# A change to a kernel

A Trainium2 kernel in raw Bass for eight cores. Each change is traced through the code before it is run; then its result is given, and at the end why.

## The inputs

From the reference program:

~~~python
D_MODEL = 1024
BATCH = 8
SEQ = 2048
DEPTH = 4
D_MIX = D_MODEL
EPS = 1e-6
GLA_HEADS = 4
GLA_DV_TOTAL = D_MIX // 2
GLA_DK_TOTAL = GLA_DV_TOTAL // 2
GLA_DK = GLA_DK_TOTAL // GLA_HEADS
GLA_DV = GLA_DV_TOTAL // GLA_HEADS
GLA_LOW_RANK = 16
GLA_GATE_NORM = 16.0
GLA_CHUNK = 64
S5_WIDTH = D_MIX // 4
S5_GROUP = 16
S5_GROUPS = S5_WIDTH // S5_GROUP
S5_STATE = 64
S5_DT_MIN = 1e-3
S5_DT_MAX = 1e-1
RG_WIDTH = D_MIX // 4
RG_HEADS = 4
RG_HEAD_DIM = RG_WIDTH // RG_HEADS
RG_CONV = 4
RG_C = 8.0
D_FF = 2816
FFN_CONV = 3
IN_SIZES = (GLA_DK_TOTAL, GLA_DK_TOTAL, GLA_DV_TOTAL, GLA_DV_TOTAL, GLA_LOW_RANK, S5_WIDTH, RG_WIDTH, RG_WIDTH)
D_IN = 2 * GLA_DK_TOTAL + 2 * GLA_DV_TOTAL + GLA_LOW_RANK + S5_WIDTH + 2 * RG_WIDTH
def setup_inputs(seed: int = 0) -> dict:
    key = jax.random.key(seed)
    ks = jax.random.split(key, 32)
    f32 = jnp.float32
    L = DEPTH
    G, P = S5_GROUPS, S5_STATE
    def nrm(k, shape, scale):
        return scale * jax.random.normal(k, shape, f32)
    def gain(k, shape):
        return 1.0 + 0.02 * jax.random.normal(k, shape, f32)
    a0 = jax.random.uniform(ks[23], (L, RG_WIDTH), f32, 0.9, 0.999)
    return {
        "x": jax.random.normal(ks[0], (BATCH, SEQ, D_MODEL), f32),
        "attn_norm": gain(ks[1], (L, D_MODEL)),
        "w_in": nrm(ks[2], (L, D_MODEL, D_IN), D_MODEL ** -0.5),
        "gla_w_gk_up": nrm(ks[3], (L, GLA_LOW_RANK, GLA_DK_TOTAL), GLA_LOW_RANK ** -0.5),
        "gla_b_gk": nrm(ks[4], (L, GLA_DK_TOTAL), 0.1),
        "gla_norm": gain(ks[5], (L, GLA_DV)),
        "s5_lambda_re": -0.5 + nrm(ks[6], (L, G, P), 0.01),
        "s5_lambda_im": jnp.pi * jnp.arange(P, dtype=f32) + nrm(ks[7], (L, G, P), 0.01),
        "s5_log_dt": jax.random.uniform(ks[8], (L, G), f32, math.log(S5_DT_MIN), math.log(S5_DT_MAX)),
        "s5_b_re": nrm(ks[9], (L, G, P, S5_GROUP), (2 * S5_GROUP) ** -0.5),
        "s5_b_im": nrm(ks[10], (L, G, P, S5_GROUP), (2 * S5_GROUP) ** -0.5),
        "s5_c_re": nrm(ks[11], (L, G, S5_GROUP, P), (2 * P) ** -0.5),
        "s5_c_im": nrm(ks[12], (L, G, S5_GROUP, P), (2 * P) ** -0.5),
        "s5_d": nrm(ks[13], (L, S5_WIDTH), 1.0),
        "s5_w_glu": nrm(ks[14], (L, S5_WIDTH, S5_WIDTH), S5_WIDTH ** -0.5),
        "s5_b_glu": nrm(ks[15], (L, S5_WIDTH), 0.01),
        "s5_norm": gain(ks[16], (L, S5_WIDTH)),
        "rg_conv_w": nrm(ks[17], (L, RG_CONV, RG_WIDTH), RG_CONV ** -0.5),
        "rg_conv_b": nrm(ks[18], (L, RG_WIDTH), 0.01),
        "rg_w_a": nrm(ks[19], (L, RG_HEADS, RG_HEAD_DIM, RG_HEAD_DIM), RG_HEAD_DIM ** -0.5),
        "rg_b_a": nrm(ks[20], (L, RG_WIDTH), 0.01),
        "rg_w_x": nrm(ks[21], (L, RG_HEADS, RG_HEAD_DIM, RG_HEAD_DIM), RG_HEAD_DIM ** -0.5),
        "rg_b_x": nrm(ks[22], (L, RG_WIDTH), 0.01),
        "rg_lambda": jnp.log(a0) - jnp.log1p(-a0),
        "rg_norm": gain(ks[24], (L, RG_WIDTH)),
        "w_out": nrm(ks[25], (L, D_MIX, D_MODEL), D_MIX ** -0.5),
        "mlp_norm": gain(ks[26], (L, D_MODEL)),
        "w_up": nrm(ks[27], (L, D_MODEL, 2 * D_FF), D_MODEL ** -0.5),
        "mlp_conv_w": nrm(ks[28], (L, FFN_CONV, D_FF), FFN_CONV ** -0.5),
        "mlp_conv_b": nrm(ks[29], (L, D_FF), 0.01),
        "w_down": nrm(ks[30], (L, D_FF, D_MODEL), D_FF ** -0.5),
        "final_norm": gain(ks[31], (D_MODEL,)),
    }
~~~

## The kernel

This version passes the check below. Parts that the changes do not touch are left out, as marked.

~~~python
import contextlib
import math
import numpy as np
import concourse.bass as bass
import concourse.mybir as mybir
from concourse.bass_utils import run_bass_kernel_spmd
F32 = mybir.dt.float32
BF16 = mybir.dt.bfloat16
I32 = mybir.dt.int32
ALU = mybir.AluOpType
AF = mybir.ActivationFunctionType
DEPTH = 4
NT = 2048
TB = 512
NBB = 4
DM = 1024
DFF = 2816
NJ = 22
EPS = 1e-6
PI = math.pi
# ... lines 21 to 28 left out
class Steps:
    def __init__(self, handle, names):
        self.h = handle
        self.place = {n: i for i, n in enumerate(names)}
        assert len(self.place) == len(names)
        self.per = len(names)
        self.n = 0
    def at(self, blk, name):
        return blk * self.per + self.place[name] + 1
    def end(self, blk):
        return (blk + 1) * self.per
    def did(self, ins, blk, name):
        assert self.n + 1 == self.at(blk, name), (self.n, blk, name)
        ins.then_inc(self.h, 1)
        self.n += 1
class Loads:
    def __init__(self, handle):
# ... lines 46 to 51 stand in the diff
    LAST0 = NBLK - NBB
    def dram(name, shape, dt=F32, kind="ExternalInput"):
        return nc.dram_tensor(name, shape, dt, kind=kind).ap()
    x_d = dram("x", [DM, NT])
    out_d = dram("out", [DM, NT], kind="ExternalOutput")
    xs_d = nc.dram_tensor("xs", [DM, NT], F32).ap()
    cc_d = dram("cc", [128, NCC])
    id_d = dram("idm", [128, 128])
    seg_d = dram("seg", [128, TB])
    pl_d = dram("pl", [DEPTH, 128, NPL])
    pz_d = dram("pz", [DEPTH, 128, NPS])
    win_d = dram("w_in", [DEPTH, 14, 128, 8, 128])
    wgl_d = dram("w_gl", [DEPTH, 128, 8, 16])
    wv_d = dram("w_v", [DEPTH, 128, 8, 512])
# ... lines 66 to 71 stand in the diff
    wglu_d = dram("wglu", [DEPTH, 256, 256])
    cur = [16512]
    SB_TOP = 229376
    def alloc(name, shape, dt, at=None):
        size = int(np.prod(shape[1:])) * (4 if dt in (F32, I32) else 2)
        off = ((cur[0] if at is None else at) + 31) // 32 * 32
        assert off + size <= SB_TOP, (name, shape, off, size, off + size - SB_TOP)
        t = nc.alloc_sbuf_tensor_at(name, list(shape), dt, offset=off)
        if at is None:
            cur[0] = off + size
        return t, off + size
    def A_(name, shape, dt):
        return alloc(name, shape, dt)[0]
    xb = [A_("xb%d" % i, [128, 8, TB], F32) for i in range(3)]
    AM = A_("AM", [128, 8, TB], BF16)
    AF_ = A_("AF", [128, 8, TB], BF16)
    interm = A_("interm", [128, NJ, TB], BF16)
    upw = [A_("upw%d" % i, [128, 8, 256], BF16) for i in range(3)]
    wdn0 = cur[0]
    wdn = [A_("wdn%d" % i, [128, NJ, 128], BF16) for i in range(2)]
    wv, wv_end = alloc("wv", [128, 8, 512], BF16, at=wdn0)
    assert wv_end <= cur[0]
    wct = [A_("wct%d" % i, [128, 8, 128], BF16) for i in range(4)]
    qkg0 = cur[0]
    qT = A_("qT", [128, 2, TB], BF16)
    kT = A_("kT", [128, 2, TB], BF16)
    gT = A_("gT", [128, 4, TB], BF16)
# ... lines 99 to 113 left out
    U = A_("U", [128, 2, 2, 128], F32)
# ... lines 115 to 144 left out
    identb = A_("identb", [128, 128], BF16)
    onesb = A_("onesb", [128, 128], BF16)
    segb = A_("segb", [128, TB], BF16)
# ... lines 148 to 150 left out
    wgk = A_("wgk_sb", [128, 256], BF16)
    rgw = A_("rgw", [128, 2, 2, 64], BF16)
    wglu = A_("wglu_sb", [128, 2, 256], BF16)
# ... lines 154 to 165 left out
    def SA(name, shape, dt=F32):
# ... lines 167 to 185 left out
    def sem(name):
        return st.enter_context(nc.semaphore(name))
    K8 = range(8)
    INT = ['u0', 'u1', 'x0', 'x1', 'r0', 'r1', 'q0', 'q1', 'k0', 'k1', 'v0', 'v1', 'v2', 'v3', 'g0', 'g1', 'g2', 'g3', 'gl']
    IN_AT = {0: (0, 1), 1: (2, 3), 3: (4, 5), 4: (6, 7), 5: (8, 9), 6: (10, 11), 7: (12, 13), 8: (14, 15), 9: (16, 17), 10: (18,)}
    IN_ACT = ['u0', 'x0', 'r0', 'r1', 'q0', 'k0', 'v0', 'v2', 'g0', 'g1', 'g2', 'g3', 'gl']
    IN_DVE = ['u1', 'x1', 'q1', 'k1', 'v1', 'v3', 'g0', 'g1', 'g2', 'g3']
    nm_act = Steps(sem("nm_act"), [*K8, 'ln', 'ex'])
    nm_pe = Steps(sem("nm_pe"), ['s'])
    nm_dve = Steps(sem("nm_dve"), list(K8))
    ip_pe = Steps(sem("ip_pe"), INT)
    ip_act = Steps(sem("ip_act"), IN_ACT)
    ip_dve = Steps(sem("ip_dve"), IN_DVE)
    rg_pool = Steps(sem("rg_pool"), ['hist', ('hl', 0), ('hl', 1)])
    rg_act = Steps(sem("rg_act"), [(s, k) for k in range(2) for s in ('xcb', 'tr', 'ti', 'ea', 'e2', 'ln', 'ex')]
                   + [('sq', 0), ('sq', 1), 'nln', 'nex'])
    rg_dve = Steps(sem("rg_dve"), [('c%d' % i, 0) for i in range(4)] + [('min', 0), ('m1', 0)] + [('c%d' % i, 1) for i in range(4)]
                   + [('m2', 0), ('scan', 0), ('mul', 0), ('min', 1), ('m1', 1), ('m2', 1), ('scan', 1), ('mul', 1), ('n', 0), ('n', 1)])
    rg_pe = Steps(sem("rg_pe"), [('gr', 0), ('gi', 0), ('gr', 1), ('gi', 1), 'n'])
    s5_dve = Steps(sem("s5_dve"), ['a0', 'a1', 'a2', 'a3', 'a4', 'a5', *[(s, pr) for pr in K8 for s in 'ri'],
                                   'o0', 'o1', 'o2', 'o3', 'o4', 'o5', ('y', 0), ('y', 1), ('gl', 0), ('gl', 1), ('n', 0), ('n', 1)])
    s5_act = Steps(sem("s5_act"), [('gelu', 0), ('gelu', 1), ('th', 0), ('th', 1), ('sq', 0), ('sq', 1), 'ln', 'ex'])
    s5_pe = Steps(sem("s5_pe"), [*[('h', a) for a in range(4)], ('y', 0), ('y', 1), ('glu', 0), ('glu', 1), 'n'])
    s5_pool = Steps(sem("s5_pool"), ['p0', 'p1', 'p2', 'p3', 'cr', 'ci', 's0', ('c', 0), ('c', 1)])
    ga_act = Steps(sem("ga_act"), ['e0', 'e1', 'l0', 'l1', 'r', 'eq0', 'eq1', 'ek0', 'ek1', 'kt0',
                                   *[x for p in range(2) for x in [('V', p, n) for n in K8] + [('sq', 2 * p), ('sq', 2 * p + 1),
                                     ('ln', 2 * p), ('ln', 2 * p + 1), ('ex', 2 * p), ('ex', 2 * p + 1)]]])
    ga_dve = Steps(sem("ga_dve"), ['sc0', 'sc1', 'gm', 'cy', 'gd', 're', 'D0', 'D1', 'q0', 'q1', 'k0', 'k1', 'kt1',
                                   *[x for p in range(2) for x in [('m', 2 * p), ('m', 2 * p + 1)] + [('U', p, n) for n in K8]
                                     + [('stt', 2 * p), ('stt', 2 * p + 1), ('mul', 2 * p), ('mul', 2 * p + 1)]]])
    ga_pe = Steps(sem("ga_pe"), ['gk0', 'gk1', 'tr0', 'tr1', *[x for p in range(2) for x in
                  [('sc', 2 * p), ('sc', 2 * p + 1), ('kv', p), ('O', 2 * p), ('O', 2 * p + 1), ('ss', 2 * p), ('ss', 2 * p + 1)]]])
    op_pe = Steps(sem("op_pe"), list(K8))
    op_dve = Steps(sem("op_dve"), list(K8))
    ff_pe = Steps(sem("ff_pe"), [(s, j) for j in range(NJ) for s in 'ug'] + [('d', i) for i in K8])
    ff_act = Steps(sem("ff_act"), [x for j in range(NJ) for x in ([('gelu', j - 1)] if j else []) + [('c', j), ('i', j)]] + [('gelu', NJ - 1)])
    ff_dve = Steps(sem("ff_dve"), [x for j in range(NJ) for x in ([('tt', j - 1)] if j else []) + [('s1', j), ('s2', j)]] + [('tt', NJ - 1)])
    ff_pool = Steps(sem("ff_pool"), [x for j in range(NJ) for x in ([('cy', j - 1)] if j else []) + [('h', j)]] + [('cy', NJ - 1)])
    fd_dve = Steps(sem("fd_dve"), list(K8))
    cst_dve = Steps(sem("cst_dve"), ['ones', 'eps0', 'eps1', 'eps2', 'hpi', 'ln8', 'lnh', 'kt', 'e5', 's0'])
    su_dve = Steps(sem("su_dve"), ['g0', 'g1', 'g2', 'g3', 'k1', 'k2', 'nb', 'ha', 'hx', 'hg', 'tA', 'clip9', 'w8', 'ang', 'clipT',
                                   'abs9', 'absT', 'B', 'E5r', 'E5', 'Wr', 'W'])
    su_chain = Steps(sem("su_chain"), [0])
    su_act = Steps(sem("su_act"), ['e', 'l', 'dt', 'eA', 'mag', 'sn9', 'snT', 'cs9', 'csT', *[('KT', a) for a in range(4)],
# ... lines 230 to 241 stand in the diff
    rows_by_s = lambda ap: ap.rearrange("p (c s) -> p s c", s=8)
    PLc = lambda l, c, n=1: pl[l % 2][:, c:c + n]
    G_AN, G_MN, G_FN, G_GN, G_S5, G_RG = 0, 8, 16, 24, 25, 27
    R_K1, R_K2, R_NB, R_HA, R_HX, R_HG = 0, 2, 4, 6, 8, 10
    Gc = lambda l, c: gains[l % 2][:, c:c + 1]
    Rc = lambda l, c: rgc[l % 2][:, c:c + 1]
    WCT = 23
    nwct = lambda m, i: WCT * m + i
    IN_W = {n: i for i, n in enumerate([n for n in INT if n[0] != 'v'])}
    up_slot = lambda s, j: (NJ * s + j) % 3
    up_cnt = lambda s, j: (NJ * s + j) // 3 + 1
    dn_cnt = lambda s, i: s * 4 + i // 2 + 1
    ERS = [Aa, T2]
    lastlayer = lambda s: s >= LAST0
    def xload_cnt(m):
        return m // 3 + 1
    NFQ = 2 * NBLK
    NF_ORDER = [LAST0 + 1, LAST0 + 2, LAST0, LAST0 + 3]
    RELOAD = LAST0
# ... lines 261 to 266 stand in the diff
        def mm(out, lhsT, rhs, start, stop, **kw):
            return e.matmul(out, lhsT=lhsT, rhs=rhs, start=start, stop=stop, **kw)
        def norm_sum(q, src):
            if q == 0:
# ... lines 271 to 273 left out
            for k in K8:
                e.wait_ge(nm_act.h, nm_act.at(q, k))
                ins = mm(ps[:, 4, :], onesb[:], src[:, k, :], k == 0, k == 7)
            nm_pe.did(ins, q, 's')
        def in_free(m, c):
            if c >= 0:
                n = INT[c]
                s = ip_dve if n in IN_DVE else ip_act
                e.wait_ge(s.h, s.at(m, n))
        def in_tile(m, c):
            n = INT[c]
            bank = 4 + c % 2
            if c == 0:
                e.wait_ge(nm_dve.h, nm_dve.end(2 * m))
# ... lines 288 to 292 left out
            if c == 4:
                e.wait_ge(s5_dve.h, s5_dve.at(m, 'a4'))
            else:
# ... lines 296 to 308 stand in the diff
            ip_pe.did(ins, m, n)
        def rg_gates(m, k):
            if k == 0:
                e.wait_ge(lw_l.h, lw_l.after(6 * (m // NBB + 1)))
# ... lines 313 to 316 left out
            for gi in range(2):
                for hl in range(2):
                    ins = mm(ps[QS(hl), 6 + gi, :], rgw[QS(hl), gi, k, :], xcb[QS(hl), :], True, True)
                rg_pe.did(ins, m, (('gr', 'gi')[gi], k))
        def s5_h(m):
            e.wait_ge(ip_act.h, ip_act.at(m, 'x0'))
            e.wait_ge(ip_dve.h, ip_dve.at(m, 'x1'))
            for k in range(2):
                for ri in range(2):
                    off = k * 128 + ri * 64
                    for s in K8:
# ... lines 328 to 379 left out
        def ga_scores(m, p):
            for hl in range(2):
# ... lines 382 to 385 left out
                else:
                    e.wait_ge(ga_dve.h, ga_dve.at(m, ('stt', hl)))
# ... lines 388 to 391 left out
        def ga_kv(m, p):
# ... lines 393 to 397 left out
            for n in K8:
                hh, b = n % 2, n // 2
                for hl in range(2):
                    h = 2 * p + hl
                    ins = mm(ps[QS(hl), 6 + hh, b * 128:(b + 1) * 128], ktok[QS(hh), b, p, QS(hl)],
                             vtok[QS(hh), b, h * 128:(h + 1) * 128], True, True)
            ga_pe.did(ins, m, ('kv', p))
        def ga_out(m, p):
            for hl in range(2):
                h = 2 * p + hl
                e.wait_ge(ga_dve.h, ga_dve.at(m, ('m', h)))
                for b in range(4):
                    tb = slice(b * 128, (b + 1) * 128)
                    mm(ps[:, 4 + hl, tb], vtok[:, b, h * 128:(h + 1) * 128], PT[:, hl, tb], b == 0, False, skip_group_check=True)
                for n in range(1 if m % NBB == 0 else 0, 8):
                    e.wait_ge(ga_act.h, ga_act.at(m, ('V', p, n)))
                    ins = mm(ps[:, 4 + hl, n * 64:(n + 1) * 64], Vb[QS(hl), n, :], qT[QS(hl), p, n * 64:(n + 1) * 64],
                             False, n == 7, skip_group_check=True)
                ga_pe.did(ins, m, ('O', h))
        def ga_ss(m, p):
            e.wait_ge(ga_dve.h, ga_dve.at(m, ('U', p, 7)))
            for hl in range(2):
                h = 2 * p + hl
                e.wait_ge(ga_act.h, ga_act.at(m, ('sq', h)))
                ins = mm(ps[:, 6 + hl, :], onesb[:], AM[:, h, :], True, True)
# ... lines 423 to 429 stand in the diff
                e.wait_ge(s5_dve.h, s5_dve.end(m))
            if i >= 4:
                e.wait_ge(op_dve.h, op_dve.at(m, i - 4))
            for k in K8:
                ins = mm(ps[:, 4 + i % 4, :], wct[w % 4][:, k, :], AM[:, k, :], k == 0, k == 7)
            op_pe.did(ins, m, i)
        def mix_step(m, j):
            if j == 2:
                s5_h(m)
            for c in IN_AT.get(j, ()):
# ... lines 440 to 482 left out
        def setup_wh(l, n):
            k, ri, s4 = n // 4, n // 2 % 2, n % 2
            bank = 6 + n % 2
            if l == 0 and n == 0:
                e.wait_ge(idb_l.h, idb_l.after(1))
            if n >= 2:
                e.wait_ge(su_act.h, su_act.at(l, ('WH', n - 2)))
            for i in range(4):
                ins = mm(ps[:, bank, i * 128:(i + 1) * 128], Wx[:, k, 4 * s4 + i, ri, :], identb[:], True, True)
            su_pe.did(ins, l, ('WH', n))
        def tail_step(s, m, i):
            if i in (0, 1) and m is not None:
                for t in (2, 3, 4) if i == 0 else (5, 6, 7):
                    out_tile(m, t)
            if i == 3 and m is not None:
                norm_sum(2 * m + 1, AF_)
            if m is not None and m % NBB == 3 and m + 1 < NBLK:
# ... lines 500 to 508 left out
                    for n in (5, 6, 7):
                        setup_wh(l, n)
            if i == 6 and m is not None and m + 1 < NBLK:
                norm_sum(2 * m + 2, AM)
# ... lines 513 to 519 stand in the diff
                    e.wait_ge(ff_act.h, ff_act.at(s, ('i', j - 2)))
                elif s > 0:
                    e.wait_ge(fd_dve.h, fd_dve.at(s - 1, 4 + j))
                for k in K8:
                    ins = mm(ps[:, j % 2, :], upw[sl][:, k, 0:128], AF_[:, k, :], k == 0, k == 7)
                ff_pe.did(ins, s, ('u', j))
            else:
                if j >= 2:
                    e.wait_ge(ff_dve.h, ff_dve.at(s, ('tt', j - 2)))
                elif s > 0:
                    e.wait_ge(fd_dve.h, fd_dve.at(s - 1, 6 + j))
                for k in K8:
# ... lines 532 to 538 stand in the diff
                e.wait_ge(ff_dve.h, ff_dve.at(s, ('tt', NJ - 2)))
            elif i >= 4:
                e.wait_ge(fd_dve.h, fd_dve.at(s, i - 4))
            for j in range(NJ):
                if i == 0:
                    e.wait_ge(ff_dve.h, ff_dve.at(s, ('tt', j)))
                ins = mm(ps[:, i % 4, :], wdn[i % 2][:, j, :], interm[:, j, :], j == 0, j == NJ - 1)
            ff_pe.did(ins, s, ('d', i))
        for l in range(1):
            setup_kt(l)
            for n in K8:
                setup_wh(l, n)
        norm_sum(0, AM)
        for s in range(-1, NBLK):
            m = s + 1 if s + 1 < NBLK else None
            for j in range(NJ):
                if s >= 0:
                    up(s, j, 0)
                if m is not None:
# ... lines 558 to 560 left out
                if s == NBLK - 1 and j in (2, 6, 16):
                    n = (2, 6, 16).index(j)
                    norm_sum(NFQ + n, AM)
            for i in K8:
# ... lines 565 to 569 left out
    def scalar_program(e):
# ... lines 571 to 575 left out
        def norm_rstd(q):
            e.wait_ge(nm_pe.h, nm_pe.at(q, 's'))
            if q > 0:
                e.wait_ge(nm_dve.h, nm_dve.end(q - 1))
# ... lines 580 to 582 left out
        def norm1_sq(m):
            e.wait_ge(x_l[m % 3].h, x_l[m % 3].after(xload_cnt(m)))
            if m > 0:
                e.wait_ge(op_pe.h, op_pe.end(m - 1))
            norm_sq(2 * m, xb[m % 3], AM)
        def norm2_sq(m):
            e.wait_ge(op_dve.h, op_dve.end(m))
            if m > 0:
                e.wait_ge(ff_pe.h, ff_pe.at(m - 1, ('g', NJ - 1)))
            norm_sq(2 * m + 1, xb[m % 3], AF_)
        def nf_sq(n):
            f = NF_ORDER[n]
            q = NFQ + n
            if n == 0:
                e.wait_ge(op_pe.h, op_pe.end(NBLK - 1))
                e.wait_ge(fd_dve.h, fd_dve.end(f))
            else:
                e.wait_ge(nm_pe.h, nm_pe.at(q - 1, 's'))
                if f == RELOAD:
                    e.wait_ge(x_l[nf_buf[f]].h, x_l[nf_buf[f]].after(xload_cnt(LAST0 + 1) + 1))
                elif f == NBLK - 1:
                    e.wait_ge(fd_dve.h, fd_dve.end(f))
            norm_sq(q, xb[nf_buf[f]], AM)
        def evict(m, n, out):
            e.wait_ge(ip_pe.h, ip_pe.at(m, n))
            c = INT.index(n)
            return act(out, ps[:, 4 + c % 2, :], AF.Copy)
        def ev(m, n):
            c = INT.index(n)
            bank = ps[:, 4 + c % 2, :]
            e.wait_ge(ip_pe.h, ip_pe.at(m, n))
# ... lines 614 to 632 left out
            else:
                e.wait_ge(rg_pe.h, rg_pe.at(m, ('gi', 1)))
                ins = e.copy(out=gkl[0:16, :], in_=ps[0:16, 4 + c % 2, :])
            ip_act.did(ins, m, n)
        def rg_xcb(m, k):
            e.wait_ge(rg_dve.h, rg_dve.at(m, ('c3', k)))
            if k == 1:
                e.wait_ge(rg_pe.h, rg_pe.at(m, ('gi', 0)))
            rg_act.did(e.copy(out=xcb[:], in_=XC[:, k, :]), m, ('xcb', k))
        def rg_tanh(m, k):
            l = m // NBB
            if k == 1:
                e.wait_ge(rg_dve.h, rg_dve.at(m, ('mul', 0)))
                e.wait_ge(rg_pool.h, rg_pool.at(m, ('hl', 0)))
            e.wait_ge(rg_pe.h, rg_pe.at(m, ('gr', k)))
            rg_act.did(act(T1[:], ps[:, 6, :], AF.Tanh, scale=0.5, bias=Rc(l, R_HA + k)), m, ('tr', k))
            e.wait_ge(rg_pe.h, rg_pe.at(m, ('gi', k)))
# ... lines 650 to 672 left out
        def mix_sq(m):
            e.wait_ge(ip_pe.h, ip_pe.end(m))
# ... lines 675 to 689 left out
        def mix_rstd(m):
# ... lines 691 to 693 left out
            e.wait_ge(rg_pool.h, rg_pool.at(m, ('hl', 1)))
# ... lines 695 to 712 left out
        def ga_v(m, p):
            for n in K8:
# ... lines 715 to 721 left out
                src = U[:, p, (n + 1) % 2, :]
# ... lines 723 to 802 left out
        def up_pre(s, j):
# ... lines 804 to 806 left out
            e.wait_ge(ff_pe.h, ff_pe.at(s, ('u', j)))
# ... lines 808 to 821 left out
        def setup_step(l, n):
            P = l % 2
            if n == 0:
                e.wait_ge(pl_l[P].h, pl_l[P].after(l // 2 + 1))
                if l >= 2:
                    e.wait_ge(fd_dve.h, fd_dve.end(NBB * l - 5))
# ... lines 828 to 849 left out
        def setup_evict(l, first, last):
            if first < 0:
                e.wait_ge(su_pe.h, su_pe.at(l, 'KT'))
                e.wait_ge(cst_dve.h, cst_dve.end(0))
                for a in range(4):
                    rows = slice(32 * a, 32 * a + 32)
# ... lines 856 to 861 left out
        def tail_step(s, m, i):
            if m is not None and m % NBB == 3 and m + 1 < NBLK:
# ... lines 864 to 870 left out
            if m is not None and i == 2:
                norm2_sq(m)
            elif m is not None and i == 3:
                norm_rstd(2 * m + 1)
            elif m is not None and m + 1 < NBLK and i == 5:
# ... lines 876 to 881 stand in the diff
        norm1_sq(0)
        norm_rstd(0)
        for s in range(-1, NBLK):
            m = s + 1 if s + 1 < NBLK else None
# ... lines 886 to 891 stand in the diff
                        setup_step(m // NBB + 1, j - 14)
                if s == NBLK - 1 and j in (2, 6, 16):
                    n = (2, 6, 16).index(j)
                    nf_sq(n)
                    norm_rstd(NFQ + n)
            if s >= 0:
                gelu(s, NJ - 1)
            for i in K8:
                tail_step(s, m, i)
        nf_sq(3)
        norm_rstd(NFQ + 3)
    @block.vector
    def vector_program(e):
        def tt_(out, in0, in1, op):
            return e.tensor_tensor(out=out, in0=in0, in1=in1, op=op)
        def ts_(out, in0, s1, s2, op0, op1=None):
            if s2 is None:
# ... lines 909 to 928 left out
        def ev(m, n):
            c = INT.index(n)
            bank = ps[:, 4 + c % 2, :]
            e.wait_ge(ip_pe.h, ip_pe.at(m, n))
# ... lines 933 to 964 left out
        def rg_scan(m, k):
# ... lines 966 to 969 left out
            if m % NBB > 0:
                e.wait_ge(rg_pool.h, rg_pool.at(m - 1, ('hl', k)))
# ... lines 972 to 1037 left out
        def ga_scan(m):
            e.wait_ge(sgb_l.h, sgb_l.after(1))
# ... lines 1040 to 1067 left out
        def ga_mask(m, p):
            for hl in range(2):
                h = 2 * p + hl
                e.wait_ge(ga_pe.h, ga_pe.at(m, ('sc', h)))
                if p == 1:
                    e.wait_ge(ga_pe.h, ga_pe.at(m, ('O', hl)))
# ... lines 1074 to 1099 left out
        def out_add(m, i):
            e.wait_ge(op_pe.h, op_pe.at(m, i))
# ... lines 1102 to 1174 left out
        def tt_up(s, j):
            e.wait_ge(ff_act.h, ff_act.at(s, ('gelu', j)))
            e.wait_ge(ff_pe.h, ff_pe.at(s, ('g', j)))
            ff_dve.did(tt_(interm[:, j, :], cv[j % 2][:], ps[:, 2 + j % 2, :], ALU.mult), s, ('tt', j))
        def down_add(s, i):
            e.wait_ge(ff_pe.h, ff_pe.at(s, ('d', i)))
# ... lines 1181 to 1183 left out
        def setup_step(l, n):
            P = l % 2
            gn, rc = gains[P], rgc[P]
            def after():
                if state['last'] is not None:
                    e.wait_ge(*state['last'])
# ... lines 1190 to 1210 left out
            if n == 0:
                e.wait_ge(pl_l[P].h, pl_l[P].after(l // 2 + 1))
                e.wait_ge(cst_l.h, cst_l.after(1))
# ... lines 1214 to 1271 left out
            elif n == 5:
                e.wait_ge(pz_l.h, pz_l.after(l + 1))
# ... lines 1274 to 1319 left out
        def tail_step(s, m, i):
# ... lines 1321 to 1326 left out
            if m is not None and i == 3:
                norm(2 * m + 1, xb[m % 3], AF_, m // NBB, G_MN)
            elif m is not None and m + 1 < NBLK and i == 6:
                norm(2 * m + 2, xb[(m + 1) % 3], AM, (m + 1) // NBB, G_AN)
        def nf(n):
            f = NF_ORDER[n]
            X = xb[nf_buf[f]]
            norm(NFQ + n, X, X, f // NBB, G_FN)
# ... lines 1335 to 1337 left out
        norm(0, xb[0], AM, 0, G_AN)
        for s in range(-1, NBLK):
            m = s + 1 if s + 1 < NBLK else None
            for j in range(NJ):
                if s >= 0:
                    taps(s, j)
                if m is not None:
                    mix_step(m, j)
                    if m % NBB == 3 and m + 1 < NBLK and j >= 14:
                        setup_step(m // NBB + 1, j - 14)
                if s == NBLK - 1 and j in (2, 6, 16):
                    nf((2, 6, 16).index(j))
            if s >= 0:
                tt_up(s, NJ - 1)
            for i in K8:
                if s >= 0:
                    down_add(s, i)
                tail_step(s, m, i)
# ... lines 1356 to 1410 stand in the diff
                e.wait_ge(ff_dve.h, ff_dve.at(s, ('s2', j - 2)))
            elif s > 0:
                e.wait_ge(ff_dve.h, ff_dve.end(s - 1))
# ... lines 1414 to 1419 left out
        def keep(s, j):
            e.wait_ge(ff_act.h, ff_act.at(s, ('c', j)))
            e.wait_ge(ff_pool.h, ff_pool.at(s, ('h', j)))
            ff_pool.did(e.tensor_copy(out=carry[:, j, :], in_=us[j % 2][:, TB:TB + 2]), s, ('cy', j))
        def tt(out, in0, in1, op, m, name):
            s5_pool.did(e.tensor_tensor(out=out, in0=in0, in1=in1, op=op), m, name)
        def mix_step(m, j):
            if j == 0:
# ... lines 1428 to 1431 left out
                else:
                    e.wait_ge(rg_dve.h, rg_dve.end(m - 1))
                    ins = e.tensor_copy(out=rx[:, :, 0:3], in_=rx[:, :, TB:TB + 3])
                rg_pool.did(ins, m, 'hist')
            elif j == 5:
                e.wait_ge(s5_dve.h, s5_dve.at(m, ('i', 7)))
                gr, gi, tc, ts = [t[:, :, 63] for t in (Gr, Gi, Tc, Ts)]
                tt(gct[:, 0, :], gr, tc, ALU.mult, m, 'p0')
                tt(gct[:, 1, :], gi, ts, ALU.mult, m, 'p1')
                tt(gct[:, 2, :], gr, ts, ALU.mult, m, 'p2')
                tt(gct[:, 3, :], gi, tc, ALU.mult, m, 'p3')
# ... lines 1443 to 1455 left out
            elif j == 6:
                e.wait_ge(rg_dve.h, rg_dve.at(m, ('scan', 0)))
                rg_pool.did(e.tensor_copy(out=hlast[:, 0:1], in_=T1[:, TB - 1:TB]), m, ('hl', 0))
            elif j == 10:
# ... lines 1460 to 1515 stand in the diff
                        zero_wx(l)
                        layer_loads(l)
    @block.sync
    def sync_program(e):
        xv = x_d.rearrange("(k p) t -> p k t", p=128)
        sv = xs_d.rearrange("(k p) t -> p k t", p=128)
        ov = out_d.rearrange("(k p) t -> p k t", p=128)
        tk = lambda s: slice((s % NBB) * TB, (s % NBB + 1) * TB)
# ... lines 1524 to 1526 left out
                e.wait_ge(ff_act.h, ff_act.end(NBB * (l - 1) - 1))
            e.dma_start(out=pl[l % 2][:], in_=pl_d[l]).then_inc(pl_l[l % 2].h, 16)
        def load_pz(l):
            if l > 0:
                e.wait_ge(rg_dve.h, rg_dve.at(NBB * l - 1, ('mul', 1)))
            e.dma_start(out=pz[:], in_=pz_d[l]).then_inc(pz_l.h, 16)
        e.dma_start(out=cst[:], in_=cc_d).then_inc(cst_l.h, 16)
        load_pl(0)
        load_pz(0)
        for m in range(min(3, NBLK)):
# ... lines 1537 to 1554 stand in the diff
            e.wait_ge(nm_dve.h, nm_dve.end(NFQ + n))
            e.dma_start(out=ov[:, :, tk(f)], in_=xb[nf_buf[f]][:]).then_inc(st_l.h, 16)
            if n == 0:
                e.wait_ge(st_l.h, st_l.after(out_cnt(0)))
                b = nf_buf[RELOAD]
                e.dma_start(out=xb[b][:], in_=sv[:, :, tk(RELOAD)]).then_inc(x_l[b].h, 16)
        e.wait_ge(st_l.h, st_l.after(out_cnt(3)))
    st.close()
    return nc
def host_prep(inputs):
    f = lambda n: np.ascontiguousarray(np.asarray(inputs[n], dtype=np.float32))
    cc = np.zeros((128, NCC), np.float32)
    s = np.arange(128)[:, None]
# ... lines 1568 to 1571 left out
    seg = np.broadcast_to((np.arange(TB) % 64 != 0).astype(np.float32)[None, :], (128, TB))
    pl = np.zeros((DEPTH, 128, NPL), np.float32)
    pz = np.zeros((DEPTH, 128, NPS), np.float32)
    def tile_vec(v, nt):
        return v.reshape(DEPTH, nt, 128).transpose(0, 2, 1)
    pl[:, :, PL_AN:PL_AN + 8] = tile_vec(f('attn_norm'), 8)
    pl[:, :, PL_MN:PL_MN + 8] = tile_vec(f('mlp_norm'), 8)
    pl[:, :, PL_FN:PL_FN + 8] = np.broadcast_to(f('final_norm').reshape(8, 128).T[None], (DEPTH, 128, 8))
# ... lines 1580 to 1584 left out
    pl[:, :, PL_RCW:PL_RCW + 8] = f('rg_conv_w').reshape(DEPTH, 4, 2, 128).transpose(0, 3, 2, 1).reshape(DEPTH, 128, 8)
# ... lines 1586 to 1590 left out
    pl[:, :, PL_MCW:PL_MCW + 66] = f('mlp_conv_w').reshape(DEPTH, 3, NJ, 128).transpose(0, 3, 2, 1).reshape(DEPTH, 128, 66)
# ... lines 1592 to 1610 left out
    return dict(cc=cc, idm=np.eye(128, dtype=np.float32), seg=np.ascontiguousarray(seg), pl=pl, pz=pz, w_in=w_in,
                w_gl=tiles(win, 1536, 1, 16)[:, 0], w_v=tiles(win, 512, 1, 512)[:, 0], w_out=tiles(f('w_out'), 0, 8, 128),
                w_up=w_up, w_down=tiles(f('w_down'), 0, 8, 128), wgk=f('gla_w_gk_up'), rwa=f('rg_w_a'), rwx=f('rg_w_x'),
                wglu=f('s5_w_glu'))
# ... lines 1615 to 1628 left out
~~~

## The check

Each version is built for the chip and then run in the instruction-level simulator with its race detector on. The run must end, and the outputs must be finite and agree with the reference within bounds. A version can fail by a data race, a semaphore race, a deadlock, NaN or inf, wrong values, a read of memory that it has not written, or a refusal by the build. The simulator fills memory that was never written with NaN and refuses most reads of bytes that still belong to an earlier tile.

## Change 1, to the kernel above

~~~diff
--- before.py
+++ after.py
@@ -46,6 +46,17 @@
         self.h = handle
     def after(self, count):
         return 16 * count
+class Ring:
+    def __init__(self, handles, depth, wide):
+        self.soft, self.hard = handles[:depth], handles[depth:]
+        self.depth, self.wide = depth, wide
+    def sig(self, n):
+        return Loads((self.soft if n < self.wide else self.hard)[n % self.depth])
+    def landed(self, n):
+        count = n // self.depth + 1
+        if n >= self.wide:
+            count -= len(range(n % self.depth, self.wide, self.depth))
+        return self.sig(n).h, 16 * count
 def build_program(nlayers=DEPTH):
     nc = bass.Bass("TRN2", target_bir_lowering=False)
     NBLK = NBB * nlayers
@@ -66,6 +77,13 @@
     wout_d = dram("w_out", [DEPTH, 8, 128, 8, 128])
     wup_d = dram("w_up", [DEPTH, NJ, 128, 8, 256])
     wdn_d = dram("w_down", [DEPTH, 8, 128, NJ, 128])
+    low = lambda name, shape: nc.dram_tensor(name, shape, BF16).ap()
+    win_b = low("win_b", [DEPTH, 14, 128, 8, 128])
+    wgl_b = low("wgl_b", [DEPTH, 128, 8, 16])
+    wv_b = low("wv_b", [DEPTH, 128, 8, 512])
+    wout_b = low("wout_b", [DEPTH, 8, 128, 8, 128])
+    wup_b = low("wup_b", [DEPTH, NJ, 128, 8, 256])
+    wdn_b = low("wdn_b", [DEPTH, 8, 128, NJ, 128])
     wgk_d = dram("wgk", [DEPTH, 16, 256])
     rwa_d = dram("rwa", [DEPTH, 4, 64, 64])
     rwx_d = dram("rwx", [DEPTH, 4, 64, 64])
@@ -230,12 +248,15 @@
                                    *[('WH', n) for n in K8]])
     su_pe = Steps(sem("su_pe"), ['KT', *[('WH', n) for n in K8]])
     su_pool = Steps(sem("su_pool"), ['Wx0'])
-    cst_l, idb_l, sgb_l, pz_l, lw_l, wv_l, st_l = [Loads(sem(n)) for n in ("cst_l", "idb_l", "sgb_l", "pz_l", "lw_l", "wv_l", "st_l")]
+    cst_l, idb_l, sgb_l, pz_l, lw_l, st_l = [Loads(sem(n)) for n in ("cst_l", "idb_l", "sgb_l", "pz_l", "lw_l", "st_l")]
+    low_l = Loads(sem("low_l"))
     pl_l = [Loads(sem("pl_l%d" % i)) for i in range(2)]
     x_l = [Loads(sem("x_l%d" % i)) for i in range(3)]
-    wct_l = [Loads(sem("wct_l%d" % i)) for i in range(4)]
-    up_l = [Loads(sem("up_l%d" % i)) for i in range(3)]
-    dn_l = [Loads(sem("dn_l%d" % i)) for i in range(2)]
+    ring = lambda name, depth, wide: Ring([sem("%s_%d" % (name, i)) for i in range(2 * depth)], depth, wide)
+    wct_l = ring("wct_l", 4, NBB * 23)
+    up_l = ring("up_l", 3, NBB * NJ)
+    dn_l = ring("dn_l", 2, NBB * 8)
+    wv_l = ring("wv_l", 1, NBB)
     bcl = lambda ap, n: ap.unsqueeze(2).broadcast_to([ap.shape[0], ap.shape[1], n])
     QS = lambda hl: slice(hl * 64, (hl + 1) * 64)
     by_s = lambda k: uT[:, k, :].rearrange("p (s c) -> p s c", s=8)
@@ -261,6 +282,43 @@
     nf_buf = {LAST0: (LAST0 + 1) % 3, LAST0 + 1: (LAST0 + 1) % 3, LAST0 + 2: (LAST0 + 2) % 3, LAST0 + 3: (LAST0 + 3) % 3}
     st_cnt = lambda s: s + 1
     out_cnt = lambda n: LAST0 + 1 + n + 1
+    def load(e, sig, out, in_):
+        e.dma_start(out=out, in_=in_).then_inc(sig.h, 16)
+    def load_wct(e, m, i):
+        w = nwct(m, i)
+        l = m // NBB
+        if w >= 4:
+            pm, pi = (w - 4) // WCT, (w - 4) % WCT
+            if pi < 15:
+                e.wait_ge(ip_pe.h, ip_pe.at(pm, [n for n in INT if n[0] != 'v'][pi]))
+            else:
+                e.wait_ge(op_pe.h, op_pe.at(pm, pi - 15))
+        t = wct[w % 4]
+        if i < 14:
+            load(e, wct_l.sig(w), t[:], (win_b if l else win_d)[l][i])
+        elif i == 14:
+            load(e, wct_l.sig(w), t[:, :, 0:16], (wgl_b if l else wgl_d)[l])
+        else:
+            load(e, wct_l.sig(w), t[:], (wout_b if l else wout_d)[l][i - 15])
+    def load_wv(e, m):
+        if m >= 2:
+            e.wait_ge(ff_pe.h, ff_pe.end(m - 2))
+        load(e, wv_l.sig(m), wv[:], (wv_b if m >= NBB else wv_d)[m // NBB])
+    def load_up(e, s, j):
+        sl = up_slot(s, j)
+        g = NJ * s + j - 3
+        if g >= 0:
+            e.wait_ge(ff_pe.h, ff_pe.at(g // NJ, ('g', g % NJ)))
+        load(e, up_l.sig(NJ * s + j), upw[sl][:], (wup_b if s >= NBB else wup_d)[s // NBB][j])
+    def load_dn(e, s, i):
+        if i >= 2:
+            e.wait_ge(ff_pe.h, ff_pe.at(s, ('d', i - 2)))
+        elif s + 1 < NBLK:
+            e.wait_ge(ip_pe.h, ip_pe.at(s + 1, 'v3'))
+        else:
+            e.wait_ge(ff_pe.h, ff_pe.end(s - 1))
+        load(e, dn_l.sig(8 * s + i), wdn[i % 2][:], (wdn_b if s >= NBB else wdn_d)[s // NBB][i])
+    NLOW = 24 + NJ + 8
     block = st.enter_context(nc.Block())
     @block.tensor
     def tensor_program(e):
@@ -296,13 +354,13 @@
                 in_free(m, c - 2)
             if n[0] == 'v':
                 if n == 'v0':
-                    e.wait_ge(wv_l.h, wv_l.after(m + 1))
+                    e.wait_ge(*wv_l.landed(m))
                 tb = int(n[1])
                 for k in K8:
                     ins = mm(ps[:, bank, :], AM[:, k, tb * 128:(tb + 1) * 128], wv[:, k, :], k == 0, k == 7)
             else:
                 w = nwct(m, IN_W[n])
-                e.wait_ge(wct_l[w % 4].h, wct_l[w % 4].after(w // 4 + 1))
+                e.wait_ge(*wct_l.landed(w))
                 M = 16 if n == 'gl' else 128
                 for k in K8:
                     ins = mm(ps[0:M, bank, :], wct[w % 4][:, k, 0:M], AM[:, k, :], k == 0, k == 7)
@@ -423,7 +481,7 @@
                 ga_pe.did(ins, m, ('ss', h))
         def out_tile(m, i):
             w = nwct(m, 15 + i)
-            e.wait_ge(wct_l[w % 4].h, wct_l[w % 4].after(w // 4 + 1))
+            e.wait_ge(*wct_l.landed(w))
             if i == 0:
                 e.wait_ge(ga_dve.h, ga_dve.end(m))
                 e.wait_ge(rg_dve.h, rg_dve.end(m))
@@ -513,7 +571,7 @@
         def up(s, j, part):
             sl = up_slot(s, j)
             if part == 0:
-                e.wait_ge(up_l[sl].h, up_l[sl].after(up_cnt(s, j)))
+                e.wait_ge(*up_l.landed(NJ * s + j))
                 if j == 0:
                     e.wait_ge(nm_dve.h, nm_dve.end(2 * s + 1))
                 if j >= 2:
@@ -532,7 +590,7 @@
                     ins = mm(ps[:, 2 + j % 2, :], upw[sl][:, k, 128:256], AF_[:, k, :], k == 0, k == 7)
                 ff_pe.did(ins, s, ('g', j))
         def down(s, i):
-            e.wait_ge(dn_l[i % 2].h, dn_l[i % 2].after(dn_cnt(s, i)))
+            e.wait_ge(*dn_l.landed(8 * s + i))
             if i < 2:
                 e.wait_ge(ff_act.h, ff_act.at(s, ('i', NJ - 2 + i)))
             elif i == 2:
@@ -876,6 +934,16 @@
                 norm1_sq(m + 1)
             elif m is not None and m + 1 < NBLK and i == 6:
                 norm_rstd(2 * m + 2)
+        xv = x_d.rearrange("(k p) t -> p k t", p=128)
+        sv = xs_d.rearrange("(k p) t -> p k t", p=128)
+        tk = lambda s: slice((s % NBB) * TB, (s % NBB + 1) * TB)
+        def spill(s):
+            e.wait_ge(fd_dve.h, fd_dve.end(s))
+            e.dma_start(out=sv[:, :, tk(s)], in_=xb[s % 3][:]).then_inc(st_l.h, 16)
+        def fetch(s):
+            e.wait_ge(st_l.h, st_l.after(st_cnt(s - 3)))
+            src = xv if s < NBB else sv
+            e.dma_start(out=xb[s % 3][:], in_=src[:, :, tk(s)]).then_inc(x_l[s % 3].h, 16)
         for n in range(10):
             setup_step(0, n)
         setup_evict(0, -1, 8)
@@ -886,6 +954,10 @@
             for j in range(NJ):
                 if s >= 0:
                     up_pre(s, j)
+                if j == 2 and 1 <= s <= LAST0 + 1:
+                    spill(s - 1)
+                if j == 12 and 1 <= s <= LAST0 + 1 and s + 2 < NBLK:
+                    fetch(s + 2)
                 if m is not None:
                     mix_step(m, j)
                     if m % NBB == 3 and m + 1 < NBLK and j >= 14:
@@ -1356,55 +1428,27 @@
         nf(3)
     @block.gpsimd
     def pool_program(e):
-        def load(sig, out, in_):
-            e.dma_start(out=out, in_=in_).then_inc(sig.h, 16)
         def layer_loads(l):
             if l > 0:
                 e.wait_ge(ga_pe.h, ga_pe.at(NBB * l - 1, 'gk1'))
-            load(lw_l, wgk[0:16, :], wgk_d[l])
+            load(e, lw_l, wgk[0:16, :], wgk_d[l])
             for gi, wd in enumerate((rwa_d, rwx_d)):
                 src = wd[l].rearrange("(k hl) i j -> hl i k j", hl=2)
                 for hl in range(2):
-                    load(lw_l, rgw[QS(hl), gi, :, :], src[hl])
-            load(lw_l, wglu[:], wglu_d[l].rearrange("(k p) c -> p k c", p=128))
+                    load(e, lw_l, rgw[QS(hl), gi, :, :], src[hl])
+            load(e, lw_l, wglu[:], wglu_d[l].rearrange("(k p) c -> p k c", p=128))
         def zero_wx(l):
             if l > 0:
                 e.wait_ge(ga_dve.h, ga_dve.end(NBB * l - 1))
             su_pool.did(e.memset(Wx[:], 0.0), l, 'Wx0')
-        def load_wct(m, i):
-            w = nwct(m, i)
-            l = m // NBB
-            if w >= 4:
-                pm, pi = (w - 4) // WCT, (w - 4) % WCT
-                if pi < 15:
-                    e.wait_ge(ip_pe.h, ip_pe.at(pm, [n for n in INT if n[0] != 'v'][pi]))
-                else:
-                    e.wait_ge(op_pe.h, op_pe.at(pm, pi - 15))
-            t = wct[w % 4]
-            if i < 14:
-                load(wct_l[w % 4], t[:], win_d[l][i])
-            elif i == 14:
-                load(wct_l[w % 4], t[:, :, 0:16], wgl_d[l])
-            else:
-                load(wct_l[w % 4], t[:], wout_d[l][i - 15])
-        def load_wv(m):
-            if m >= 2:
-                e.wait_ge(ff_pe.h, ff_pe.end(m - 2))
-            load(wv_l, wv[:], wv_d[m // NBB])
-        def load_up(s, j):
-            sl = up_slot(s, j)
-            g = NJ * s + j - 3
-            if g >= 0:
-                e.wait_ge(ff_pe.h, ff_pe.at(g // NJ, ('g', g % NJ)))
-            load(up_l[sl], upw[sl][:], wup_d[s // NBB][j])
-        def load_dn(s, i):
-            if i >= 2:
-                e.wait_ge(ff_pe.h, ff_pe.at(s, ('d', i - 2)))
-            elif s + 1 < NBLK:
-                e.wait_ge(ip_pe.h, ip_pe.at(s + 1, 'v3'))
-            else:
-                e.wait_ge(ff_pe.h, ff_pe.end(s - 1))
-            load(dn_l[i % 2], wdn[i % 2][:], wdn_d[s // NBB][i])
+        def lower(l, n):
+            groups = [(win_d, win_b, 14), (wgl_d, wgl_b, 1), (wv_d, wv_b, 1), (wout_d, wout_b, 8), (wup_d, wup_b, NJ), (wdn_d, wdn_b, 8)]
+            for wide, narrow, count in groups:
+                if n < count:
+                    a, b = (wide[l], narrow[l]) if count == 1 else (wide[l][n], narrow[l][n])
+                    load(e, low_l, b.rearrange("p k c -> p (k c)"), a.rearrange("p k c -> p (k c)"))
+                    return
+                n -= count
         def hist(s, j):
             u = us[j % 2]
             if j >= 2:
@@ -1460,56 +1504,70 @@
                 e.wait_ge(rg_dve.h, rg_dve.at(m, ('scan', 1)))
                 rg_pool.did(e.tensor_copy(out=hlast[:, 1:2], in_=T1[:, TB - 1:TB]), m, ('hl', 1))
         PRE = 4
-        load(idb_l, identb[:], id_d)
-        load(sgb_l, segb[:], seg_d)
+        load(e, idb_l, identb[:], id_d)
+        load(e, sgb_l, segb[:], seg_d)
         layer_loads(0)
         zero_wx(0)
         for i in range(4):
-            load_wct(0, i)
+            load_wct(e, 0, i)
         for s in range(-1, NBLK):
             m = s + 1 if s + 1 < NBLK else None
             if m is not None:
-                load_wv(m)
+                if m < NBB:
+                    load_wv(e, m)
             for j in range(NJ):
+                if s % NBB != 2 and j < 18 and (s + 1) // NBB + 1 < nlayers:
+                    lower((s + 1) // NBB + 1, 18 * ((s + 1) % NBB) + j)
                 if s >= 0:
                     if j > 0:
                         keep(s, j - 1)
                     hist(s, j)
                     if s == 0 and j == 0:
-                        load_up(0, 2)
+                        load_up(e, 0, 2)
                     elif j + 2 < NJ:
-                        load_up(s, j + 2)
+                        if s < NBB:
+                            load_up(e, s, j + 2)
                     elif s + 1 < NBLK:
-                        load_up(s + 1, j + 2 - NJ)
+                        if s + 1 < NBB:
+                            load_up(e, s + 1, j + 2 - NJ)
                 if m is not None:
                     mix_step(m, j)
                     done = [n for c in IN_AT.get(j - 1, ()) for n in [INT[c]] if n[0] != 'v']
                     for n in done:
-                        load_wct(m, IN_W[n] + 4)
+                        if m < NBB:
+                            load_wct(e, m, IN_W[n] + 4)
                 if j == 9 and s >= 0:
-                    load_dn(s, 0)
-                    load_dn(s, 1)
+                    if s < NBB:
+                        load_dn(e, s, 0)
+                    if s < NBB:
+                        load_dn(e, s, 1)
             if s >= 0:
                 keep(s, NJ - 1)
             if s == -1:
-                load_up(0, 0)
-                load_up(0, 1)
+                load_up(e, 0, 0)
+                load_up(e, 0, 1)
             for i in K8:
                 if i in (0, 1) and m is not None:
                     for t in ((0, 1) if i == 0 else ()):
-                        load_wct(m, 19 + t)
+                        if m < NBB:
+                            load_wct(e, m, 19 + t)
                 if m is not None:
                     if i == 0:
-                        load_wct(m, 21)
+                        if m < NBB:
+                            load_wct(e, m, 21)
                     elif i == 1:
-                        load_wct(m, 22)
+                        if m < NBB:
+                            load_wct(e, m, 22)
                         if m + 1 < NBLK:
-                            load_wct(m + 1, 0)
+                            if m + 1 < NBB:
+                                load_wct(e, m + 1, 0)
                     elif i == 2 and m + 1 < NBLK:
                         for t in (1, 2, 3):
-                            load_wct(m + 1, t)
+                            if m + 1 < NBB:
+                                load_wct(e, m + 1, t)
                 if s >= 0 and i < 6:
-                    load_dn(s, i + 2)
+                    if s < NBB:
+                        load_dn(e, s, i + 2)
                 if m is not None and m % NBB == 3 and m + 1 < NBLK:
                     l = m // NBB + 1
                     if i == 0:
@@ -1537,18 +1595,42 @@
             e.dma_start(out=xb[m][:], in_=xv[:, :, tk(m)]).then_inc(x_l[m].h, 16)
         if nlayers > 1:
             load_pl(1)
-        for s in range(NBLK):
-            if s <= LAST0:
-                e.wait_ge(fd_dve.h, fd_dve.end(s))
-                e.dma_start(out=sv[:, :, tk(s)], in_=xb[s % 3][:]).then_inc(st_l.h, 16)
-                if s + 3 < NBLK:
-                    e.wait_ge(st_l.h, st_l.after(st_cnt(s)))
-                    src = xv if s + 3 < NBB else sv
-                    e.dma_start(out=xb[s % 3][:], in_=src[:, :, tk(s + 3)]).then_inc(x_l[s % 3].h, 16)
+        for s in range(-1, NBLK):
+            m = s + 1 if s + 1 < NBLK else None
+            if m is not None and m >= NBB:
+                load_wv(e, m)
+            for j in range(NJ):
+                if s >= NBB and j + 2 < NJ:
+                    load_up(e, s, j + 2)
+                elif s + 1 >= NBB and s + 1 < NBLK and j + 2 >= NJ:
+                    load_up(e, s + 1, j + 2 - NJ)
+                if m is not None and m >= NBB:
+                    for n in [INT[c] for c in IN_AT.get(j - 1, ())]:
+                        if n[0] != 'v':
+                            load_wct(e, m, IN_W[n] + 4)
+                if j == 9 and s >= NBB:
+                    load_dn(e, s, 0)
+                    load_dn(e, s, 1)
+            for i in K8:
+                if m is not None and m >= NBB and i == 0:
+                    for t in (19, 20, 21):
+                        load_wct(e, m, t)
+                elif m is not None and i == 1:
+                    if m >= NBB:
+                        load_wct(e, m, 22)
+                    if m + 1 < NBLK and (m + 1) % NBB == 0:
+                        e.wait_ge(low_l.h, low_l.after(NLOW * ((m + 1) // NBB)))
+                    if m + 1 < NBLK and m + 1 >= NBB:
+                        load_wct(e, m + 1, 0)
+                elif m is not None and i == 2 and m + 1 < NBLK and m + 1 >= NBB:
+                    for t in (1, 2, 3):
+                        load_wct(e, m + 1, t)
+                if s >= NBB and i < 6:
+                    load_dn(e, s, i + 2)
             l = s // NBB + 1
-            if s % NBB == 1 and l < nlayers:
+            if s >= 0 and s % NBB == 1 and l < nlayers:
                 load_pz(l)
-            if s % NBB == 3 and l >= 1 and l + 1 < nlayers:
+            if s >= 0 and s % NBB == 3 and l + 1 < nlayers:
                 load_pl(l + 1)
         for n in range(4):
             f = NF_ORDER[n]
~~~

### Trace

1. The hunks in order.
- `Ring` holds two semaphore sets, soft for loads below `wide` and hard for the rest, with `sig` and `landed`.
- Six bf16 DRAM scratch tensors are added: `win_b` to `wdn_b`.
- `wct_l`, `up_l`, `dn_l`, `wv_l` become rings, and `low_l` is new.
- `load_wct`, `load_wv`, `load_up`, `load_dn` move to common scope, take an engine, and pick the bf16 source for layers 1 to 3.
- Four PE waits change to `landed`.
- ScalarE gains `spill` at j=2 and `fetch` at j=12.
- Pool gains `lower` and keeps tile loads only for blocks 0 to 3.
- Sync loses the spill loop and gets the tile loads for blocks 4 to 15, with `load_pz` and `load_pl` still at the end of each iteration.

2. Ring counts. For `wct_l`, depth is 4 and wide is 92. For n=0, 4 and 91 the counts are 1, 2 and 23. For n=92, 92//4+1=24 less 23 gives 1 on the hard handle. For `up_l`, depth 3 and wide 88, n=88 sits in slot 1; 88//3+1=30, and `range(1,88,3)` has 29 entries, leaving 1. For `dn_l`, n=32 gives 17-16=1; for `wv_l`, n=4 gives 5-4=1. All agree with one +16 per load.

3. Does the lowering cover a layer once? The groups hold 14+1+1+8+22+8=54, and `NLOW` is 24+22+8=54. At s=-1, 0, 1 the index runs 0..17, 18..35, 36..53 for layer 1; s=2 is skipped; s=3 begins layer 2. The fp32 to bf16 cast is issued from GpSimd, where the Trainium skill places casting DMAs. The bf16 loads on sync are plain copies from bf16 to bf16 tiles, which HWDGE takes. Layer 0 stays on Pool with the cast. Legal.

4. Are the narrow tensors written before they are read? Sync waits `low_l.after(NLOW * ((m + 1) // NBB))` at m=3, tail i=1, before `load_wct(e, 4, 0)`, the first read of layer 1. That is 864, the full count of layer 1. Later layers follow at m=7 and m=11 with 1728 and 2592.

5. Can other increments meet that 864? Pool issues `lower(2, 0)` at s=3, j=0. Nothing printed makes Pool await sync's pass of the wait at s=2; its last printed tile-load wait there is `load_dn(2, 7)` on `('d', 5)`. So an increment of layer 2 could come before that wait passes. In time the layer 1 copies were issued a whole block earlier. This is a possible semaphore race, and stays open.

6. Spill and fetch. At s=1: `spill(0)` after `fd_dve.end(0)`, then `fetch(3)` waits `st_cnt(0)`=1, so 16. At s=13: `spill(12)`, then `fetch(15)` waits 13*16. Each spill is awaited before the next on the same program, so one is in flight at a time. `fetch(4)` at s=2 reads `sv` of block 0, stored at s=1 and counted. The buffer of `fetch(s + 2)` is (s-1)%3, which that spill has read. The outputs begin after `nm_dve.end(NFQ)`, which hangs on block 15's mixing and so on `fetch(15)`; `out_cnt(0)`=14 is 13 spills plus one. Closed.

7. The `wv`/`wdn` alias at the handover. `load_wv(e, 4)` on sync waits `ff_pe.end(2)`; Pool's `load_dn(e, 3, 0)` waits `ip_pe.at(4, 'v3')`, which follows `landed(4)`. Both directions are ordered.

8. The tile loads now share sync's program with `load_pz`. Does a wait there stand in front of a load it depends on? The line is `if s >= 0 and s % NBB == 1 and l < nlayers: load_pz(l)`, and `load_pz` waits `rg_dve.at(NBB * l - 1, ('mul', 1))`.
- s=1: l=1, the wait is on block 3's `('mul', 1)`. Block 3 is mixed at s=2, and its tiles come from Pool (`m < NBB`). Sync resumes.
- s=5: l=2, the wait is on block 7's `('mul', 1)`. Block 7 is m=7, mixed in iteration s=6.

9. What has sync issued for block 7 by the end of iteration s=5? In its tail, m=6: `load_wct(e, 7, 0)` at i=1 and tiles 1, 2, 3 at i=2. These are u0, u1, x0, x1. Tile 4, r0, comes from `load_wct(e, m, IN_W[n] + 4)` with n='u0', at m=7, j=1, so in iteration s=6. `load_wv(e, 7)` and `load_up(e, 6, 2)` also stand in s=6, after `load_pz(2)` in program order. Pool skips all of them, since 7 and 6 are not below 4.

10. Follow the cycle. PE's `in_tile(7, 4)` for r0 waits `wct_l.landed(165)`: slot 1, hard, 165//4+1=42 less 23 gives 19, so 304. The load numbered 165 is the one behind sync's blocked wait. Sooner still, PE's `up(6, 2, 0)` waits `up_l.landed(134)`, the load of (6, 2), also behind it; PE runs its program in order, so it stops at j=2 of s=6, before the mix work at j=3. The recurrence's gates `('gr', 0)` to `('gi', 1)` are PE matmuls in the order of `rg_pe`, and block 7's r0 and r1 tiles sit at j=3. `rg_tanh` waits `rg_pe.at(m, ('gr', k))`, and `('mul', 1)` stands near the end of `rg_dve`'s list, after `('scan', 1)`. The DVE body is left out, but its step names and the gate waits put that step after the gates of block 7. Thus sync waits on `mul`, `mul` on the PE, and the PE on sync's own later loads.

11. Does a second issuer break the cycle? The only sources of loads for `up_l` n=134 are `load_up` on sync and on Pool, and Pool's is under `if s < NBB`. ScalarE issues only spill and fetch. Nothing breaks it. The former program had sync wait there while Pool issued tiles, so the same wait was harmless; moving the tiles onto that queue removes that freedom.

12. Ranking. The cycle at s=5 and s=6 is met on every schedule with four layers. The `low_l` overlap of step 5 comes earlier in the program but needs one layer's copies to lag behind a later layer's. The forecast is that the run stops with sync in `load_pz(2)` and the PE waiting for the tile of `up(6, 2)`; a semaphore race on `low_l` is the second candidate.

Verdict before the run: it deadlocks (chance of passing: 3 in 100).

### Result

The version deadlocked.

~~~text
DeadlockException: Deadlock detected!
simulate(): machine quiescent with 5 timeline(s) still parked — deadlock:
  Core 0: ACT waits for PE, PE waits for SP, SP waits for DVE, DVE waits for ACT.
  Core 0: ACT is stuck at I-25458 (EventSemaphore, just before kernel.py:872): ff_pe (Sem119) is 316 and must be >= 317. PE I-9539 (Matmult, kernel.py:326) would add 1, but comes 9 instructions after I-9530, where PE is stuck; 515 more instructions would add to it.
  Core 0: PE is stuck at I-9530 (EventSemaphore, just before kernel.py:326): up_l_5 (Sem155) is 240 and must be >= 256. SP I-40356 (DMACopy, kernel.py:286) would add 16, but comes 5 instructions after I-40351, where SP is stuck; 72 more instructions would add to it.
  Core 0: SP is stuck at I-40351 (EventSemaphore, just before kernel.py:1590): rg_dve (Sem108) is 140 and must be >= 158. DVE I-32498 (TensorScalarPtr, kernel.py:982) would add 1, but comes 6 instructions after I-32492, where DVE is stuck; 179 more instructions would add to it.
  Core 0: DVE is stuck at I-32492 (EventSemaphore, just before kernel.py:984): ff_act (Sem120) is 402 and must be >= 404. ACT I-25461 (TensorCopy, kernel.py:872) would add 1, but comes 3 instructions after I-25458, where ACT is stuck; 653 more instructions would add to it.
  Core 0: PL is stuck at I-38549 (EventSemaphore, just before kernel.py:1467): ff_act (Sem120) is 402 and must be >= 403. ACT I-25461 (TensorCopy, kernel.py:872) would add 1, but comes 3 instructions after I-25458, where ACT is stuck; 653 more instructions would add to it.
~~~

## Trying a fix

Steps 8 to 10 found it: SP stops in load_pz(2), rg_dve 140 against 158, while PE lacks up_l_5 256, load 134 behind it. The wait must follow block 7's loads but precede DVE's setup step 5. For step 5's open low_l overlap, use one count per layer.

~~~diff
--- before.py
+++ after.py
@@ -250,5 +250,5 @@
     su_pool = Steps(sem("su_pool"), ['Wx0'])
     cst_l, idb_l, sgb_l, pz_l, lw_l, st_l = [Loads(sem(n)) for n in ("cst_l", "idb_l", "sgb_l", "pz_l", "lw_l", "st_l")]
-    low_l = Loads(sem("low_l"))
+    low_l = [Loads(sem("low_l%d" % i)) for i in range(nlayers)]
     pl_l = [Loads(sem("pl_l%d" % i)) for i in range(2)]
     x_l = [Loads(sem("x_l%d" % i)) for i in range(3)]
@@ -1447,5 +1447,5 @@
                 if n < count:
                     a, b = (wide[l], narrow[l]) if count == 1 else (wide[l][n], narrow[l][n])
-                    load(e, low_l, b.rearrange("p k c -> p (k c)"), a.rearrange("p k c -> p (k c)"))
+                    load(e, low_l[l], b.rearrange("p k c -> p (k c)"), a.rearrange("p k c -> p (k c)"))
                     return
                 n -= count
@@ -1609,4 +1609,6 @@
                         if n[0] != 'v':
                             load_wct(e, m, IN_W[n] + 4)
+                if j == 18 and m is not None and m % NBB == 3 and m + 1 < NBLK:
+                    load_pz(m // NBB + 1)
                 if j == 9 and s >= NBB:
                     load_dn(e, s, 0)
@@ -1620,5 +1622,5 @@
                         load_wct(e, m, 22)
                     if m + 1 < NBLK and (m + 1) % NBB == 0:
-                        e.wait_ge(low_l.h, low_l.after(NLOW * ((m + 1) // NBB)))
+                        e.wait_ge(low_l[(m + 1) // NBB].h, low_l[(m + 1) // NBB].after(NLOW))
                     if m + 1 < NBLK and m + 1 >= NBB:
                         load_wct(e, m + 1, 0)
@@ -1629,6 +1631,4 @@
                     load_dn(e, s, i + 2)
             l = s // NBB + 1
-            if s >= 0 and s % NBB == 1 and l < nlayers:
-                load_pz(l)
             if s >= 0 and s % NBB == 3 and l + 1 < nlayers:
                 load_pl(l + 1)
~~~

At j=18 all input tiles of the block and up tiles through 20 are issued, so ('mul', 1) can complete; DVE asks for pz only at j=19. Each low_l handle gains exactly 54 loads, 864, with no later layer's increments. The risks are the left-out DVE position of ('mul', 1), likely no later than j=19, two or three more semaphores, and an unseen race after s=6. These seem modest. Chance of passing: 83 in 100.

The patched version deadlocked.

~~~text
DeadlockException: Deadlock detected!
simulate(): machine quiescent with 5 timeline(s) still parked — deadlock:
  Core 0: SP waits for PE, PE waits for ACT, ACT waits for SP.
  Core 0: SP is stuck at I-41364 (EventSemaphore, just before kernel.py:286): ff_pe (Sem119) is 814 and must be >= 816. PE I-22563 (Matmult, kernel.py:326) would add 1, but comes 25 instructions after I-22538, where PE is stuck; 17 more instructions would add to it.
  Core 0: PE is stuck at I-22538 (EventSemaphore, just before kernel.py:326): nm_act (Sem100) is 340 and must be >= 341. ACT I-29078 (Activation, kernel.py:630) would add 1, but comes 1 instruction after I-29077, where ACT is stuck; 19 more instructions would add to it.
[cut]
~~~

### A second try, on top of the first

The first fault is gone, since the run is now in s=15; a second one that it hid shows. The message is cut. PE's ff_pe 814 is 15*52+34, so ('g', 16) is done; SP wants 816, ('g', 17), for load_up(15, 20). PE wants nm_act 341, the first square of norm 34, NFQ+2. There nf_sq(2) on ACT normalises RELOAD, block 12, and waits for x_l of its second fetch. SP issues that fetch only in the output loop, now behind every tile load that the change put on SP. So SP waits for PE, PE for ACT, ACT for SP. Output 0 and the reload must run inside SP's last iteration, after norm NFQ at j=2 and before the loads that need j=16 finished. At j=6 both bounds hold.

~~~diff
--- before.py
+++ after.py
@@ -1596,4 +1596,12 @@
         if nlayers > 1:
             load_pl(1)
+        def put(n):
+            f = NF_ORDER[n]
+            e.wait_ge(nm_dve.h, nm_dve.end(NFQ + n))
+            e.dma_start(out=ov[:, :, tk(f)], in_=xb[nf_buf[f]][:]).then_inc(st_l.h, 16)
+            if n == 0:
+                e.wait_ge(st_l.h, st_l.after(out_cnt(0)))
+                b = nf_buf[RELOAD]
+                e.dma_start(out=xb[b][:], in_=sv[:, :, tk(RELOAD)]).then_inc(x_l[b].h, 16)
         for s in range(-1, NBLK):
             m = s + 1 if s + 1 < NBLK else None
@@ -1609,4 +1617,6 @@
                         if n[0] != 'v':
                             load_wct(e, m, IN_W[n] + 4)
+                if s == NBLK - 1 and j == 6:
+                    put(0)
                 if j == 18 and m is not None and m % NBB == 3 and m + 1 < NBLK:
                     load_pz(m // NBB + 1)
@@ -1633,12 +1643,6 @@
             if s >= 0 and s % NBB == 3 and l + 1 < nlayers:
                 load_pl(l + 1)
-        for n in range(4):
-            f = NF_ORDER[n]
-            e.wait_ge(nm_dve.h, nm_dve.end(NFQ + n))
-            e.dma_start(out=ov[:, :, tk(f)], in_=xb[nf_buf[f]][:]).then_inc(st_l.h, 16)
-            if n == 0:
-                e.wait_ge(st_l.h, st_l.after(out_cnt(0)))
-                b = nf_buf[RELOAD]
-                e.dma_start(out=xb[b][:], in_=sv[:, :, tk(RELOAD)]).then_inc(x_l[b].h, 16)
+        for n in range(1, 4):
+            put(n)
         e.wait_ge(st_l.h, st_l.after(out_cnt(3)))
     st.close()
~~~

At SP's j=6 the up tiles through 8 are issued, so norm NFQ at j=2 completes without SP. The 13 spills plus output 0 give out_cnt(0)=14, and the reload goes out before ('g', 16) is needed. Outputs 1 to 3 stay after the loop, and no printed wait of another engine needs them. The remaining risk is a race report not yet reached or a wrong value, since both earlier runs ended in deadlock. Chance of passing: 86 in 100.

The patched version passed the check.

The pass confirms both moves of SP's waits together: they cure both deadlocks and keep the change. The `low_l` split was not tested alone, and the patched version was not run on a chip. The patch gives up issue-ahead while SP waits; `put(0)` could also stand at j=10. The placement of `load_pz` guessed at left-out DVE lines. "must follow block 7's loads" is false: tiles 19 to 22 follow it. "Each low_l handle" too: `low_l[0]` gains none.

## Why change 1 failed

Sync is one in-order program: of its own loads, a wait on it may depend only on those that it has already issued. The rule is the code's own waits plus in-order issue, and it decides the layer turn and the reload before the last norms alike. In the passing kernel Pool issued every tile load, so sync could park. A chip would hang likewise: the debugging page of the Trainium skill lists unsatisfiable semaphore waits as a cause of hangs.

The trace in hindsight. Steps 8 to 10 decided it, down to `load_pz(2)` and load 134. One count is false: step 1 says four PE waits change to `landed`, but the diff changes five (two in `in_tile`, one each in `out_tile`, `up` and `down`); no later step rests on it. Step 10, with the DVE body left out, placed `mul` by the step names and the gate waits. The printed cycle reaches PE through ACT's step ('i', 2), ahead of block 7's gates.

Missed: step 6 closed the outputs without asking whether sync could reach the reload in time. The first try's run showed that second deadlock, and the patched version moves the reload into the loop.

The race suspected in step 5 was not reported in the run of change 1, which ended in the deadlock. The patched version has one `low_l` per layer.

To carry over. When tile loads move onto a queue that already holds other waits, check for each such wait that every load of that queue on which it depends, through whatever engines, is issued before it, at layer turns and at the final outputs alike.
